# A change to a kernel

A Trainium2 kernel in raw Bass. Each change is traced through the code before it is run; then its result is given, and at the end why.

## The inputs

From the reference program:

~~~python
D_MODEL = 1024
BATCH = 1
SEQ = 512
DEPTH = 1
DEC_BATCH = 8
DEC_SEQ = 4
PAST_LEN = 4096
PAGE_SIZE = 128
W_MIX = 512
N_BRANCH = 4
RG_BLOCKS = 8
RG_BLOCK = W_MIX // RG_BLOCKS
RG_CONV = 4
RG_C = 8.0
CONF_CONV = 31
POOL_WINDOWS = (2, 4, 8, 16)
POOL_GROUPS = len(POOL_WINDOWS)
POOL_GW = W_MIX // POOL_GROUPS
POOL_BUF = max(POOL_WINDOWS) - 1
SC_CONV = 3
D_FF = -(-8 * D_MODEL // (3 * 256)) * 256
IN_COLS = 8 * W_MIX + N_BRANCH * D_MODEL
ALPHA = (2 * DEPTH) ** 0.25
BETA = (8 * DEPTH) ** -0.25
LN_EPS = 1e-5
kernel_name = "hybrid_rglru_conformer_pool_shortconv_decode_step"
~~~

The reference program's inputs, by name, type and shape:

~~~text
x_prompt: float32 [1, 512, 1024]
x_sample: float32 [8, 4, 1024]
state_rglru_h: float32 [1, 8, 512]
state_rglru_conv: float32 [1, 8, 3, 512]
state_conformer_conv: float32 [1, 8, 30, 512]
state_pool: float32 [1, 8, 15, 512]
state_shortconv: float32 [1, 8, 2, 512]
w_in: float32 [1, 1024, 8192]
rg_conv_w: float32 [1, 4, 512]
rg_conv_b: float32 [1, 512]
rg_w_a: float32 [1, 8, 64, 64]
rg_b_a: float32 [1, 512]
rg_w_x: float32 [1, 8, 64, 64]
rg_b_x: float32 [1, 512]
rg_lambda: float32 [1, 512]
cf_conv_w: float32 [1, 31, 512]
cf_conv_b: float32 [1, 512]
cf_ln_g: float32 [1, 512]
cf_ln_b: float32 [1, 512]
pool_w: float32 [1, 4, 128, 128]
pool_scale: float32 [1, 512]
sc_conv_w: float32 [1, 3, 512]
w_branch: float32 [1, 4, 512, 1024]
w_out: float32 [1, 1024, 1024]
ln1_g: float32 [1, 1024]
ln1_b: float32 [1, 1024]
w_ff_gate: float32 [1, 1024, 2816]
w_ff_up: float32 [1, 1024, 2816]
w_ff_down: float32 [1, 2816, 1024]
ln2_g: float32 [1, 1024]
ln2_b: float32 [1, 1024]
~~~

## The kernel

This version passes the check below. Parts that the changes do not touch are left out, as marked.

~~~python
from contextlib import ExitStack
import concourse.bass as bass
from concourse import mybir
F32 = mybir.dt.float32
F32R = mybir.dt.float32r
ALU = mybir.AluOpType
ACT = mybir.ActivationFunctionType
ds = bass.ds
P = 128
D = 1024
W = 512
SEQ = 512
B, T = 8, 4
NT = SEQ + B * T
HALF = NT // 2
FF = 2816
KD, KW, KF = D // P, W // P, FF // P
RING = 4
RG_TAPS, CF_TAPS, SC_TAPS, POOL_BUF = 4, 31, 3, 15
ALPHA = 2.0 ** 0.25
EPS = 1e-5
A_X, A_GATE, B_VAL, B_GATE, C_IN, D_B, D_C, D_H = range(8)
IN_ORDER = (B_VAL, B_GATE, D_C, D_H, D_B, C_IN, A_X, A_GATE)
GATE_COL = 8 * W
BRANCH_ORDER = (3, 2, 0, 1)
U_MIX = KW * 8
U_OUT = U_MIX + 4 * 2 * KD
U_FF = U_OUT + KD
U_DOWN = U_FF + 2 * KF
DOWN_SPLIT = (8, 8, KF - 16)
U_END = U_DOWN + 3 * KD
T_FF = U_OUT // 2
T_DOWN = T_FF + KF
M_CONV, M_SC, M_H = 0, B * (RG_TAPS - 1), B * (RG_TAPS - 1) + B * (SC_TAPS - 1)
V_RGW = M_H + B
V_RGB, V_BA, V_BX, V_LAM = V_RGW + 4, V_RGW + 5, V_RGW + 6, V_RGW + 7
V_CFW = V_RGW + 8
V_CFB = V_CFW + CF_TAPS
V_CFG, V_CFLB, V_PSC = V_CFB + 1, V_CFB + 2, V_CFB + 3
V_SCW = V_CFB + 4
M_ROWS = V_SCW + SC_TAPS
CONF_TAPS_1, CONF_TAPS_2 = 15, 28
class Chain:
    def __init__(self, eng, sem):
        self.eng, self.sem, self.base, self.local = eng, sem, 0, 0
        self.start = 0
    def link(self, ins):
        ins.then_inc(self.sem, 1)
        self.local += 1
        return self.base + self.local
    def after(self, value):
        self.eng.wait_ge(self.sem, value)
    def enter(self, i, per):
        self.start += self.local if isinstance(self.base, int) else 0
        self.base, self.local, self.per = i * per + self.start, 0, per
    def leave(self, count):
        assert self.local == self.per, (self.local, self.per)
        self.start += self.per * count
        self.base, self.local = self.start, 0
    def flush(self):
        self.start += self.local
        self.base, self.local = self.start, 0
def build(nc, i_, o_):
    with ExitStack() as ctx:
        def sem(name):
            return ctx.enter_context(nc.semaphore(name))
        CH = NT * 4
        base = (nc.sbuf_base + 63) // 64 * 64
        top = [base]
        def take(nbytes):
            at = top[0]
            top[0] += (nbytes + 31) // 32 * 32
            assert top[0] <= nc.sbuf_usable_end, (name_of[0], top[0], nc.sbuf_usable_end)
            return at
        name_of = [""]
        def at(name, shape, dt, offset):
            name_of[0] = name
            return nc.alloc_sbuf_tensor_at(name, shape, dt, offset=offset)
        def new(name, shape, dt):
            n = 4
            for s in shape[1:]:
                n *= s
            name_of[0] = name
            return at(name, shape, dt, take(n))
        x_hi = new("x_hi", [P, KD, NT], F32R)
        x_lo = new("x_lo", [P, KD, NT], F32R)
        raw = [new(f"raw{s}", [P, 8, P], F32) for s in range(RING)]
        w_hi = [new(f"w_hi{s}", [P, 8, P], F32R) for s in range(RING)]
        w_lo = [new(f"w_lo{s}", [P, 8, P], F32R) for s in range(RING)]
# ... lines 90 to 106 left out
        S = [at(f"scr{j}", [P, NT], F32, at_s + j * CH) for j in range(4)]
# ... lines 108 to 129 left out
        Y_D, Y_C, Y_A = y
# ... lines 131 to 144 left out
        NTILE = SEQ // P
# ... lines 146 to 160 left out
        PAD_A, PAD_B, PAD_C, PAD_D = RG_TAPS - 1, CF_TAPS - 1, POOL_BUF, SC_TAPS - 1
        t2 = [at_f]
        def pad(name, n, dt=F32):
            off = t2[0]
            t2[0] += (4 * n + 31) // 32 * 32
            assert t2[0] <= at_s + 4 * CH, name
            return at(name, [P, n], dt, off)
        def padded(w):
            return w + SEQ + B * (w + T)
# ... lines 170 to 178 left out
        main = ctx.enter_context(nc.psum_tensor("main", [P, 4, 512], F32))
        aux = ctx.enter_context(nc.psum_tensor("aux", [P, 4, 512], F32))
        def slot(s):
            return main[:, 2 * s:2 * s + 2, 0:HALF]
        def aslot(s):
            return aux[:, 2 * s:2 * s + 2, 0:HALF]
        def halves(ap):
            return ap.rearrange("p (h n) -> p h n", h=2)
        def steps(ap):
            return ap.rearrange("p (b t) -> p b t", b=B)
        def pr(buf, w, first, n=SEQ):
            return buf[:, first:first + n]
        def sa(buf, w, first, n=T, b0=0, b1=B):
            return steps(buf[:, w + SEQ:w + SEQ + B * (w + T)])[:, b0:b1, first:first + n]
# ... lines 193 to 195 left out
        sm_landed = sem("sm_landed")
        sm_hi_ready, sm_lo_ready = sem("sm_hi_ready"), sem("sm_lo_ready")
        consts = sem("consts")
        ident_ready = sem("ident_ready")
# ... lines 200 to 203 left out
        raw_landed = [sem(f"raw_landed{s}") for s in range(RING)]
        w_hi_ready, w_lo_ready = sem("w_hi_ready"), sem("w_lo_ready")
        unit_done = sem("unit_done")
        tile_out = [sem("tile_out0"), sem("tile_out1")]
# ... lines 208 to 246 left out
        def rows2(ap):
            return ap.rearrange("a b w -> (a b) w")
        def rows3(ap):
            return ap.rearrange("a b r w -> (a b r) w")
        block = ctx.enter_context(nc.Block())
        @block.sync
        def _(sp):
            nc.disable_value_cache = True
            def unit(u, s, src):
                if not (isinstance(u, int) and u < RING):
                    sp.wait_ge(w_lo_ready, u - (RING - 1))
                sp.dma_start(raw[s][:, 0:src.shape[1], :], src).then_inc(raw_landed[s], 16)
            def in_col(idx, c):
                return w_in[:, :, ds(IN_ORDER[idx] * W + c * P, P)]
# ... lines 261 to 295 left out
            sp.dma_start(sm_raw[:, 2 * KW:3 * KW, :],
                         i_["pool_w"].rearrange("a g i j -> i (a g) j")).then_inc(sm_landed, 16)
            with sp.Fori(1, KW - 1 + 1) as c_1:
                c = c_1 - 1
                for idx in range(RING, 8):
# ... lines 301 to 305 left out
            for q, n in enumerate(BRANCH_ORDER):
                with sp.Fori(1, KD // 2 + 1) as i_1:
                    i = i_1 - 1
                    for mm in range(2):
                        u = i * 4 + (U_MIX + 16 * q + 2 * mm)
                        unit(u, 2 * mm, w_in[:, :, ds(i * (2 * P) + (GATE_COL + D * n + P * mm), P)])
                        unit(u + 1, 2 * mm + 1, w_br[:, n * KW:(n + 1) * KW, ds(i * (2 * P) + P * mm, P)])
            sp.wait_ge(h_copied, 1)
            sp.dma_start(rows2(o_["prompt_h"]), h_rows[0:1, :]).then_inc(stored, 16)
            sp.dma_start(rows2(o_["sample_h"]), h_rows[1:1 + B, :]).then_inc(stored, 16)
            with sp.Fori(1, KD // RING + 1) as i_1:
                i = i_1 - 1
                for m in range(RING):
                    unit(i * RING + (U_OUT + m), m, w_out[:, :, ds(i * (RING * P) + m * P, P)])
            with sp.Fori(1, KF // 2 + 1) as i_1:
                i = i_1 - 1
                for mm in range(2):
# ... lines 323 to 326 left out
            for dst, name in ((g_row, "ln2_g"), (b_row, "ln2_b")):
                sp.dma_start(dst[:, :], i_[name].to_broadcast([P, D])).then_inc(row_vecs, 16)
            with sp.Fori(1, KD // 4 + 1) as i_1:
                i = i_1 - 1
                for m in range(4):
# ... lines 332 to 348 left out
        def _(pool):
# ... lines 350 to 365 left out
            pool.memset(d_b[:, 0:1], 0.0).then_inc(db_used, 1)
            def lo(u, s, n):
                pool.wait_ge(w_hi_ready, u + 1)
                pool.tensor_tensor(w_lo[s][:, 0:n, :], raw[s][:, 0:n, :], w_hi[s][:, 0:n, :].bitcast(F32),
                                   ALU.subtract).then_inc(w_lo_ready, 1)
            for u in range(RING):
                lo(u, u, 8)
            pool.wait_ge(sm_hi_ready, 1)
            pool.tensor_tensor(sm_lo[:, :, :], sm_raw[:, :, :], sm_hi[:, :, :].bitcast(F32),
                               ALU.subtract).then_inc(sm_lo_ready, 1)
            own = Chain(pool, pool_own)
            link, after = own.link, own.after
            n = SEQ + PAD_C
            def parts(buf):
                return buf[:, 0:n], sa(buf, PAD_C, 0, PAD_C + T)
            def window_step(c, step):
                if step == 0:
                    pool.wait_ge(tails_taken, c + 1)
                    after(link(pool.tensor_copy(sa(cin_pad, PAD_C, 0, PAD_C), steps(poolT[:, c, :]))))
                    pool.wait_ge(tile_out[1], c * 4 + 4)
                sh, lost = 1 << step, (2 << step) - 1
                src = cin_pad if step == 0 else win[(step - 1) % 2]
                (d0, d1), (s0, s1) = parts(win[step % 2]), parts(src)
                link(pool.tensor_tensor(d0[:, lost:n], s0[:, lost:n], s0[:, lost - sh:n - sh], ALU.add))
                m_ = PAD_C + T
                after(link(pool.tensor_tensor(d1[:, :, lost:m_], s1[:, :, lost:m_], s1[:, :, lost - sh:m_ - sh],
                                              ALU.add)))
            def window_mean(c):
                w, m = win[c % 2], win[(c + 1) % 2]
                by = 1.0 / (2 << c)
                link(pool.tensor_scalar(m[:, POOL_BUF:SEQ], w[:, PAD_C + POOL_BUF:PAD_C + SEQ], by, None,
                                        ALU.mult))
                link(pool.tensor_scalar(steps(m[:, SEQ:NT]), sa(w, PAD_C, PAD_C), by, None, ALU.mult))
                after(link(pool.tensor_tensor(m[:, 0:POOL_BUF], w[:, PAD_C:2 * PAD_C], inv_count[:, c, :],
                                              ALU.mult)))
                link(pool.tensor_tensor(m[:, 0:SEQ], m[:, 0:SEQ], cin_pad[:, PAD_C:PAD_C + SEQ], ALU.subtract))
                pool.tensor_tensor(steps(m[:, SEQ:NT]), steps(m[:, SEQ:NT]), sa(cin_pad, PAD_C, PAD_C),
                                   ALU.subtract).then_inc(cin_used, 1)
                pool.wait_ge(cin_used, c + 2)
                after(link(pool.tensor_copy(Y_C[:, c, :], m[:, 0:NT])))
                pool.tensor_tensor(Y_C[:, c + KW, :], m[:, 0:NT], Y_C[:, c, :].bitcast(F32), ALU.subtract)\
                    .then_inc(yc_made, 1)
                pool.wait_ge(yc_made, c + 1)
            for c in range(KW):
                for j in range(8):
                    u = RING + 8 * c + j
                    lo(u, u % RING, 8 if u < U_MIX else (8, KW)[u % 2])
                    if j == 5:
                        window_step(c, 0)
                        if c >= 1:
                            window_step(c, 1)
                    if j == 6:
                        for step in range(2, c + 1):
                            window_step(c, step)
                    if j == 7:
                        window_mean(c)
            with pool.Fori(1, 16 // RING) as i:
                for u in range(RING):
                    lo(i * RING + (U_MIX + u), u, (8, KW)[u % 2])
            pool.wait_ge(bsq_ready, 1)
            after(link(pool.tensor_tensor(bsq[:, 0, :], bsq[:, 0, :], bsq[:, 1, :], ALU.add)))
            link(pool.tensor_tensor(bsq[:, 0, :], bsq[:, 0, :], bsq[:, 2, :], ALU.add))
            after(link(pool.tensor_tensor(bsq[:, 1, :], bconv[:, 0, :], bconv[:, 1, :], ALU.add)))
            link(pool.tensor_tensor(bsq[:, 0, :], bsq[:, 0, :], bsq[:, 3, :], ALU.add))
            after(link(pool.tensor_tensor(bsq[:, 1, :], bsq[:, 1, :], bconv[:, 2, :], ALU.add)))
            pool.tensor_tensor(bsq[:, 1, :], bsq[:, 1, :], bconv[:, 3, :], ALU.add).then_inc(bsq_summed, 1)
            with pool.Fori(16 // RING, (U_OUT - U_MIX) // RING) as i:
                for u in range(RING):
                    lo(i * RING + (U_MIX + u), u, (8, KW)[u % 2])
            def lo_to(u, dst, src_hi, s):
                pool.wait_ge(w_hi_ready, u + 1)
                pool.tensor_tensor(dst[:, :, :], raw[s][:, :, :], src_hi[:, :, :].bitcast(F32),
                                   ALU.subtract).then_inc(w_lo_ready, 1)
            def add_square(h, m):
                pool.wait_ge(rsq_ready, h * KD + m + 1)
                if m == 1:
                    if h == 1:
                        pool.wait_ge(stat_done, 1)
                    pool.tensor_tensor(acc_q[:, :], rsq0[:, :], rsq1[:, :], ALU.add).then_inc(sq_summed, 1)
                else:
                    pool.tensor_tensor(acc_q[:, :], acc_q[:, :], rsq[m % 2][:, :], ALU.add)\
                        .then_inc(sq_summed, 1)
                pool.wait_ge(sq_summed, h * (KD - 2) + m)
            def x1_lo(h, k):
                cols = slice(h * HALF, (h + 1) * HALF)
                pool.wait_ge(x1_hi_ready, h * KD + k + 1)
                pool.tensor_tensor(x_lo[:, k, cols], merged[:, k, cols], x_hi[:, k, cols].bitcast(F32),
                                   ALU.subtract).then_inc(x1_lo_ready, 1)
            for u in range(RING):
                lo(U_OUT + u, u, 8)
            for m in range(KD - 1):
                if m < RING:
# ... lines 458 to 460 left out
            for m in range(KD - 1):
# ... lines 462 to 466 left out
                if m < RING - 2:
                    lo(U_FF + m, m, 8)
            for m in range(RING - 2, RING):
                lo(U_FF + m, m, 8)
            for k in range(KD):
                x1_lo(1, k)
            with pool.Fori(1, 2 * KF // RING) as i:
                for u in range(RING):
                    lo(i * RING + (U_FF + u), u, 8)
            with pool.Fori(0, KD // 4) as i:
                for j in range(12):
                    lo(i * 12 + (U_DOWN + j), j % RING, DOWN_SPLIT[j % 3])
            pool.wait_ge(row_vecs, 32)
            for n, (j, cols) in enumerate(((1, slice(0, D)), (3, slice(D // 2, D)))):
# ... lines 481 to 486 left out
        def _(act):
            def hi(u, s):
                act.wait_ge(raw_landed[s], (u // RING) * 16 + 16 if isinstance(u, int) else u_quot(u, s))
                act.activation(w_hi[s][:, :, :], raw[s][:, :, :], ACT.Copy).then_inc(w_hi_ready, 1)
            def u_quot(u, s):
                return (u - s) * (16 // RING) + 16
# ... lines 493 to 501 left out
            for g in range(2):
                act.wait_ge(turned, KD + 3 + g)
                act.activation(confT[:, 2 * g:2 * g + 2, :],
                               aux[:, 1 + g, 0:480].rearrange("p (c n) -> p c n", c=2), ACT.Copy)\
                   .then_inc(conf_ready if g == 0 else tile_out[1], 1)
            act.wait_ge(turned, KD + 5)
            act.activation(poolT[:, :, :], aux[:, 3, 0:480].rearrange("p (c n) -> p c n", c=KW), ACT.Copy)\
# ... lines 509 to 515 left out
            def in_tile(idx, c):
# ... lines 517 to 531 left out
                elif kind in (C_IN, A_X):
                    buf, w, used = ((cin_pad, PAD_C, cin_used) if kind == C_IN
                                    else (ax_pad, PAD_A, ax_used))
                    act.wait_ge(used, c + 1)
                    act.wait_ge(tails_taken, c + 1)
# ... lines 537 to 544 left out
            def pack_tails(c):
                act.wait_ge(cin_used, c + 2)
                act.wait_ge(ax_used, c + 2)
                for (buf, w, n0, n1) in ((glu_pad, PAD_B, 0, 240), (cin_pad, PAD_C, 240, 360),
                                         (ax_pad, PAD_A, 360, 384), (dch_pad, PAD_D, 384, 400)):
                    ins = act.activation(steps(packed[:, n0:n1]), sa(buf, w, T, w), ACT.Copy)
                ins.then_inc(rows_packed, 1)
# ... lines 552 to 568 left out
            for idx in range(2):
                in_tile(idx, 0)
            with act.Fori(0, KW - 1) as c:
                for idx in range(2, 8):
                    in_tile(idx, c)
# ... lines 574 to 579 left out
            def gate(u, s, mm):
                act.wait_ge(unit_done, u + 1)
                act.activation(halves(sig[mm][:, :]), slot(0), ACT.Sigmoid).then_inc(tile_out[0], 1)
                hi(u + RING, s)
            def used(u, s):
                act.wait_ge(unit_done, u + 1)
                hi(u + RING, s)
# ... lines 587 to 599 left out
            def pairs(q, i, tails=False, jobs=False, deviation=False):
                u = i * 4 + (U_MIX + 16 * q)
                gate(u, 0, 0)
                if tails:
# ... lines 604 to 623 left out
            pairs(0, 0, tails=True)
            act.wait_ge(tile_out[1], U_MIX // 2 + 2)
            act.activation(bsq[:, :, :], bconv[:, :, :], ACT.Square).then_inc(bsq_ready, 1)
            act.wait_ge(tails_stored, 1 + 9 * 16 * KW)
# ... lines 628 to 638 left out
            for q in range(1, 4):
                with act.Fori(1 if q == 1 else 0, KD // 2) as i:
                    pairs(q, i)
                if q == 2:
                    act.wait_ge(h_turned, 1)
                    act.activation(h_rows[:, :], aux[0:1 + B, 0, :], ACT.Copy).then_inc(h_copied, 1)
            def square(h, m):
                act.wait_ge(r_ready, h * KD + m + 1)
                if m >= 2:
                    act.wait_ge(sq_summed, h * (KD - 2) + max(1, m - 2))
                elif h == 1 and m == 0:
                    act.wait_ge(sq_summed, KD - 2)
                elif h == 1:
                    act.wait_ge(stat_done, 1)
                act.activation(rsq[m % 2][:, :], merged[:, m, h * HALF:(h + 1) * HALF], ACT.Square)\
                   .then_inc(rsq_ready, 1)
            def std(h):
                act.wait_ge(var_ready, h + 1)
                act.activation(std_h[:, :], std_h[:, :], ACT.Sqrt).then_inc(std_ready, 1)
            def affine(h, chunks):
                def part(buf, k):
                    return buf[:, k, h * HALF:(h + 1) * HALF]
                def x1_hi(k):
                    act.wait_ge(affine_ready, h * KD + k + 1)
                    act.activation(part(x_hi, k), part(merged, k), ACT.Copy).then_inc(x1_hi_ready, 1)
# ... lines 664 to 670 left out
            for m in range(KD):
                if m < RING:
                    act.wait_ge(raw_landed[m], ((U_OUT + RING) // RING) * 16 + 16)
                    act.activation(wx_hi[m][:, :, :], raw[m][:, :, :], ACT.Copy).then_inc(w_hi_ready, 1)
                square(0, m)
            for m in range(KD):
# ... lines 677 to 686 left out
            def ff_pair(i, mm, gate_slot):
                u = i * 4 + (U_FF + 2 * mm)
                act.wait_ge(unit_done, u + 1)
                act.activation(halves(S[mm][:, :]), gate_slot, ACT.Silu).then_inc(tile_out[0], 1)
                hi(u + RING, 2 * mm)
                used(u + 1, 2 * mm + 1)
                act.wait_ge(tile_out[1], i * 2 + (T_FF + mm + 2))
                act.activation(h_hi[:, i * 2 + mm, :], S[2 + mm][:, :], ACT.Copy).then_inc(hid_hi_ready, 1)
            for mm in range(2):
                ff_pair(0, mm, (slot, aslot)[mm](0))
            with act.Fori(1, KF // 2) as i:
                for mm in range(2):
                    ff_pair(i, mm, slot(0))
            def rows(m):
                act.wait_ge(rows_turned, m + 1)
                act.activation(r_tok[:, :, m * P:m * P + P],
                               aux[:, m % 2, :].rearrange("p (j n) -> p j n", j=NTILE), ACT.Copy)
                act.activation(rs_tok[:, m * P:m * P + P], aux[0:B * T, 2 + m % 2, 0:P], ACT.Copy)\
                   .then_inc(rows_out, 1)
# ... lines 706 to 729 left out
        def _(pe):
            def passes(ps, pairs, last):
                n = len(pairs)
                for k, (wh, wl, xh, xl) in enumerate(pairs):
                    for j, (w, x) in enumerate(((wl, xh), (wh, xl), (wh, xh))):
                        for h in range(2):
                            mm = pe.matmul(ps[:, h, :], w, x[:, h * HALF:(h + 1) * HALF],
                                           start=(k == 0 and j == 0), stop=(last and k == n - 1 and j == 2))
                return mm
            def unit(u, s, xs, ps_slot, first=True, last=True, n0=0, ready=None):
                pe.wait_ge(w_lo_ready, u + 1)
                n = len(xs)
                for k, (xh, xl) in enumerate(xs):
                    if ready:
                        pe.wait_ge(ready, n0 + k + 1)
                    for j, (w, x) in enumerate(((w_lo, xh), (w_hi, xl), (w_hi, xh))):
                        for h in range(2):
                            mm = pe.matmul(slot(ps_slot)[:, h, :], w[s][:, k, :],
# ... lines 748 to 768 left out
            def in_tile(idx, c):
                pe.wait_ge(tile_out[idx % 2], c * 4 + (idx // 2 + 1))
                unit(c * 8 + idx, idx % RING, x_in, idx % 2)
# ... lines 772 to 795 left out
            def turn_tails(c):
                pe.wait_ge(ax_used, c + 2)
                pe.wait_ge(tails_out, c + 1)
                for j, (buf, w) in enumerate(((ax_pad, PAD_A), (glu_pad, PAD_B), (cin_pad, PAD_C),
                                              (dch_pad, PAD_D))):
                    pe.transpose(aux[0:30, 1, j * P:j * P + P], buf[:, w + SEQ - 30:w + SEQ], ident[:, :])
                pe.wait_ge(rows_packed, c + 1)
                for j in range(3):
                    pe.transpose(aux[0:120, 0, j * P:j * P + P], packed[:, 120 * j:120 * j + 120], ident[:, :])
                pe.transpose(aux[0:24, 2, 0:P], packed[:, 360:384], ident[:, :])
                pe.transpose(aux[0:16, 2, P:2 * P], packed[:, 384:400], ident[:, :])\
                  .then_inc(tails_taken, 1)
            with pe.Fori(0, KW - 1) as c:
                for idx in range(2, 8):
                    in_tile(idx, c)
# ... lines 811 to 815 left out
            def side(j):
                if j == 0:
                    pe.wait_ge(sm_lo_ready, 1)
                if j < KW:
                    c, t, src = j, 2 * KW + j, Y_C
                    pe.wait_ge(yc_made, c + 1)
                else:
                    c = (j - KW) // 2
                    t, src = ((j - KW) % 2) * KW + c, Y_A
# ... lines 825 to 829 left out
            def b_sums():
                pe.wait_ge(bsq_summed, 1)
                for s, src in ((0, bsq[:, 1, :]), (1, bsq[:, 0, :])):
                    pe.wait_ge(side_out, 3 * KW - 1 + s)
                    for h in range(2):
                        mm = pe.matmul(aslot(s)[:, h, :], ones[:, :], src[:, h * HALF:(h + 1) * HALF],
                                       start=True, stop=True)
                    mm.then_inc(side_done, 1)
            def pairs(q, i, xs, branch_ready, tails=False, jobs=False, deviation=False):
                for mm_ in range(2):
                    u = i * 4 + (U_MIX + 16 * q + 2 * mm_)
                    t2_ = i * 2 + ((U_MIX + 16 * q) // 2 + mm_ + 1)
                    pe.wait_ge(tile_out[0], t2_)
                    unit(u, 2 * mm_, x_in, 0)
# ... lines 844 to 854 left out
            for q in range(4):
# ... lines 856 to 866 left out
                if q == 1:
                    pairs(1, 0, xs, branch_ready, deviation=True)
                with pe.Fori(1 if q == 1 else 0, KD // 2) as i:
                    pairs(q, i, xs, branch_ready)
            def half_unit(hi_w, lo_w, xs, bank, h, ready=None, n0=0, first=True, last=True):
                cols = slice(h * HALF, (h + 1) * HALF)
                for k, (xh, xl) in enumerate(xs):
                    if ready:
                        pe.wait_ge(ready, n0 + k + 1)
                    for j, (w, x) in enumerate(((lo_w, xh), (hi_w, xl), (hi_w, xh))):
                        mm = pe.matmul(bank, w[:, k, :], x[:, cols], start=(first and k == 0 and j == 0),
                                       stop=(last and k == len(xs) - 1 and j == 2))
                return mm
            def sums(h):
                pe.wait_ge(acc_ready, h + 1)
                pe.wait_ge(sq_summed, (h + 1) * (KD - 2))
                b0, b1 = aux[:, 2 * h, 0:HALF], aux[:, 2 * h + 1, 0:HALF]
                pe.matmul(b0, ones[:, :], acc_r[:, :], start=True, stop=False)
                pe.matmul(b1, ones[:, :], acc_q[:, :], start=True, stop=False)
                pe.wait_ge(r_ready, (h + 1) * KD)
                pe.matmul(b0, ones[:, :], merged[:, KD - 1, h * HALF:(h + 1) * HALF], start=False, stop=True)
                pe.wait_ge(rsq_ready, (h + 1) * KD)
                pe.matmul(b1, ones[:, :], rsq[(KD - 1) % 2][:, :], start=False, stop=True)\
                  .then_inc(stat_done, 1)
# ... lines 891 to 893 left out
            for h in range(2):
                for m in range(KD):
# ... lines 896 to 898 left out
                    if h == 0:
                        pe.wait_ge(w_lo_ready, U_OUT + m + 1)
                    w = (w_hi[m], w_lo[m]) if m < RING else (wx_hi[m - RING], wx_lo[m - RING])
                    half_unit(*w, xs, main[:, step % 4, 0:HALF], h,
                              ready=merged_ready if step == 0 else None)\
                        .then_inc((half_done, unit_done)[h], 1)
                    if step == KD:
                        sums(0)
            for h in range(2):
                for j in range(4):
                    if h == 0:
                        pe.wait_ge(w_lo_ready, U_FF + j + 1)
                        if j < 2:
                            pe.wait_ge(half_out, 2 * KD - 3 + 2 * j)
                    elif j < 2:
                        pe.wait_ge(half_out, 2 * KD - 2 + 2 * j)
                    if j >= 2:
                        pe.wait_ge(var_ready, 1 if j == 2 else 2)
                    bank = (main, aux)[j // 2][:, 2 * (j % 2) + h, 0:HALF]
                    mm = half_unit(w_hi[j], w_lo[j], x_in, bank, h,
                                   ready=x1_lo_ready if j == 0 else None, n0=h * KD)
                    if h == 1:
                        mm.then_inc(unit_done, 1)
                    if h == 0 and j == 0:
                        sums(1)
            with pe.Fori(0, KF // 2 - 1) as i:
                for j in range(2):
                    t2_ = i * 2 + (T_FF + 3 + j)
# ... lines 927 to 930 left out
            def turn_rows(m):
                pe.wait_ge(r_ready, 2 * KD + m + 1)
                if m >= 2:
                    pe.wait_ge(rows_out, m - 1)
                r = S[m % 2]
                for j in range(NTILE):
                    pe.transpose(aux[:, m % 2, j * P:j * P + P], r[:, j * P:j * P + P], ident[:, :])
                pe.transpose(aux[0:B * T, 2 + m % 2, 0:P], r[:, SEQ:NT], ident[:, :]).then_inc(rows_turned, 1)
# ... lines 939 to 952 left out
            for h in range(2):
                k = 0
                for part, n in enumerate(DOWN_SPLIT):
                    u = U_END - 3 + part
                    if h == 0:
                        pe.wait_ge(w_lo_ready, u + 1)
                    mm = half_unit(w_hi[u % RING], w_lo[u % RING],
                                   [(h_hi[:, k + j, :], h_lo[:, k + j, :]) for j in range(n)],
                                   main[:, 2 + h, 0:HALF], h, first=(part == 0), last=(part == 2))
# ... lines 962 to 966 left out
                    if part == 0:
                        if h == 0:
                            turn_rows(KD - 2)
                        else:
                            pe.wait_ge(r_ready, 3 * KD)
                            pe.wait_ge(rows_out, KD - 2)
# ... lines 973 to 982 left out
        def _(ve):
            ch = Chain(ve, dve)
            link, after = ch.link, ch.after
            def vec(c, j):
                return miscT[:, c, j:j + 1]
            ve.wait_ge(x_hi_ready, 1)
            ve.tensor_tensor(x_lo[:, :, SEQ:NT], aux[:, 3, 0:256].rearrange("p (k n) -> p k n", k=KD),
                             x_hi[:, :, SEQ:NT].bitcast(F32), ALU.subtract).then_inc(x_lo_ready, 1)
            for k in range(KD):
                ve.wait_ge(x_hi_ready, k + 2)
                bank = (main, aux)[k // 4]
                ve.tensor_tensor(x_lo[:, k, 0:SEQ], bank[:, k % 4, :], x_hi[:, k, 0:SEQ].bitcast(F32),
                                 ALU.subtract).then_inc(x_lo_ready, 1)
            ve.wait_ge(turned, KD + 2)
            ve.tensor_copy(miscT[:, :, :], aux[:, 0, 0:KW * M_ROWS].rearrange("p (c n) -> p c n", c=KW))\
# ... lines 998 to 1000 left out
            lam = miscT[:, :, V_LAM:V_LAM + 1].rearrange("p c o -> p (c o)")
            after(link(ve.tensor_scalar(spv[:, 2, :], lam, -1.0, None, ALU.mult)))
            ve.tensor_tensor(spv[:, 0, :], lam, spv[:, 2, :], ALU.min).then_inc(lam_ready, 1)
            after(link(ve.tensor_scalar(spv[:, 3, :], spv[:, 2, :], 0.0, None, ALU.max)))
            ve.wait_ge(z_ready, 1)
            after(link(ve.tensor_scalar(spv[:, 4, :], spv[:, 1, :], 2.0, None, ALU.add)))
            after(link(ve.reciprocal(spv[:, 4, :], spv[:, 4, :])))
            after(link(ve.tensor_tensor(spv[:, 4, :], spv[:, 4, :], spv[:, 1, :], ALU.mult)))
            after(link(ve.tensor_tensor(spv[:, 5, :], spv[:, 4, :], spv[:, 4, :], ALU.mult)))
            after(link(ve.tensor_scalar(spv[:, 6, :], spv[:, 5, :], 1.0 / 17, None, ALU.mult)))
            for n in (15, 13, 11, 9, 7, 5, 3):
                after(link(ve.scalar_tensor_tensor(spv[:, 6, :], spv[:, 6, :], 1.0 / n, spv[:, 5, :],
                                                   ALU.add, ALU.mult)))
            after(link(ve.scalar_tensor_tensor(spv[:, 6, :], spv[:, 6, :], 1.0, spv[:, 4, :],
                                               ALU.add, ALU.mult)))
            after(link(ve.scalar_tensor_tensor(spv[:, 6, :], spv[:, 6, :], 2.0, spv[:, 3, :],
                                               ALU.mult, ALU.add)))
            after(link(ve.tensor_scalar(spv[:, 7, :], spv[:, 6, :], 4.0, None, ALU.mult)))
            ve.wait_ge(conf_ready, 1)
            ve.wait_ge(db_used, 1)
            def filter_taps(taps, src, w, out, out_s, weight, bias, state):
                for t in taps:
                    pin, sin = pr(src, w, t), sa(src, w, t)
                    if t == 0:
                        if bias is None:
                            state[0] = link(ve.tensor_scalar(out, pin, weight(0), None, ALU.mult))
                            state[1] = link(ve.tensor_scalar(out_s, sin, weight(0), None, ALU.mult))
                        else:
                            state[0] = link(ve.tensor_scalar(out, pin, weight(0), bias, ALU.mult, ALU.add))
                            state[1] = link(ve.tensor_scalar(out_s, sin, weight(0), bias, ALU.mult, ALU.add))
                    else:
                        after(state[0])
                        state[0] = link(ve.scalar_tensor_tensor(out, pin, weight(t), out, ALU.mult, ALU.add))
                        after(state[1])
                        state[1] = link(ve.scalar_tensor_tensor(out_s, sin, weight(t), out_s,
                                                                ALU.mult, ALU.add))
            def split(src, hi_ap, lo_ap):
                after(link(ve.tensor_copy(hi_ap, src)))
                return ve.tensor_tensor(lo_ap, src, hi_ap.bitcast(F32), ALU.subtract)
            with ve.Fori(0, KW) as c:
                ch.enter(c, PER_IN)
                ve.wait_ge(tails_taken, c + 1)
                link(ve.tensor_copy(sa(glu_pad, PAD_B, 0, PAD_B), steps(confT[:, c, :])))
                ve.wait_ge(tile_out[1], c * 4 + 2)
                ve.wait_ge(tile_out[0], c * 4 + 2)
                link(ve.tensor_tensor(glu_pad[:, PAD_B:PAD_B + SEQ], b_val[:, 0:SEQ], b_sig[:, 0:SEQ],
                                      ALU.mult))
                ve.tensor_tensor(sa(glu_pad, PAD_B, PAD_B), steps(b_val[:, SEQ:NT]), steps(b_sig[:, SEQ:NT]),
                                 ALU.mult).then_inc(glu_made, 1)
                ve.wait_ge(glu_made, c + 2)
                st_b = [None, None]
                conv_b = (glu_pad, PAD_B, bconv[:, c, 0:SEQ], steps(bconv[:, c, SEQ:NT]),
                          lambda t: vec(c, V_CFW + t), vec(c, V_CFB), st_b)
                filter_taps(range(0, CONF_TAPS_1), *conv_b)
                link(ve.tensor_copy(sa(dch_pad, PAD_D, 0, PAD_D), steps(miscT[:, c, M_SC:M_H])))
                ve.wait_ge(tile_out[0], c * 4 + 3)
                ve.wait_ge(unit_done, c * 8 + 4)
                dh = slot(1)
                link(ve.tensor_tensor(dch_pad[:, PAD_D:PAD_D + HALF], dh[:, 0, :], d_c[:, 0:HALF], ALU.mult))
                link(ve.tensor_tensor(dch_pad[:, PAD_D + HALF:PAD_D + SEQ], dh[:, 1, 0:SEQ - HALF],
                                      d_c[:, HALF:SEQ], ALU.mult))
                ve.tensor_tensor(sa(dch_pad, PAD_D, PAD_D), steps(dh[:, 1, SEQ - HALF:HALF]),
                                 steps(d_c[:, SEQ:NT]), ALU.mult).then_inc(tile_out[1], 1)
                ve.wait_ge(tile_out[1], c * 4 + 3)
                st_d = [None, None]
                filter_taps(range(SC_TAPS), dch_pad, PAD_D, acc[:, 0:SEQ], steps(acc[:, SEQ:NT]),
                            lambda t: vec(c, V_SCW + t), None, st_d)
                ve.wait_ge(tile_out[0], c * 4 + 4)
                after(st_d[1])
                ve.tensor_tensor(acc[:, :], acc[:, :], d_b[:, :], ALU.mult).then_inc(db_used, 1)
                ve.wait_ge(db_used, c + 2)
                split(acc[:, :], Y_D[:, c, :], Y_D[:, c + KW, :]).then_inc(yd_ready, 1)
                filter_taps(range(CONF_TAPS_1, CONF_TAPS_2), *conv_b)
                link(ve.tensor_copy(sa(ax_pad, PAD_A, 0, PAD_A), steps(miscT[:, c, M_CONV:M_SC])))
                ve.wait_ge(tile_out[0], c * 4 + 5)
                ve.wait_ge(yd_ready, c + 1)
                after(ch.base + ch.local)
                st_a = [None, None]
                filter_taps(range(RG_TAPS), ax_pad, PAD_A, xc[:, c, 0:SEQ], steps(xc[:, c, SEQ:NT]),
                            lambda t: vec(c, V_RGW + t), vec(c, V_RGB), st_a)
                after(st_a[1])
                after(link(ve.tensor_copy(Y_A[:, c, :], xc[:, c, :])))
                ve.tensor_tensor(Y_A[:, c + KW, :], xc[:, c, :], Y_A[:, c, :].bitcast(F32), ALU.subtract)\
                  .then_inc(ax_used, 1)
                filter_taps(range(CONF_TAPS_2, CF_TAPS), *conv_b)
                after(st_b[1])
            ch.leave(KW)
            def product(q, i, mm):
                u = i * 4 + (U_MIX + 16 * q + 2 * mm)
                ve.wait_ge(tile_out[0], i * 2 + ((U_MIX + 16 * q) // 2 + mm + 2))
                ve.wait_ge(unit_done, u + 2)
                m = i * 2 + mm
                if q == 0:
                    ve.tensor_tensor(halves(merged[:, m, :]), slot(1), halves(sig[mm][:, :]), ALU.mult)\
                      .then_inc(tile_out[1], 1)
                    return
                ve.tensor_tensor(halves(prod[:, :]), slot(1), halves(sig[mm][:, :]), ALU.mult)\
                  .then_inc(tile_out[1], 1)
                ve.wait_ge(tile_out[1], i * 2 + ((U_MIX + 16 * q) // 2 + mm + 2))
                v = link(ve.tensor_tensor(merged[:, m, :], merged[:, m, :], prod[:, :], ALU.add))
                after(v)
                if q == 3:
                    split(merged[:, m, :], Y_C[:, m, :], Y_A[:, m, :]).then_inc(merged_ready, 1)
            def recurrence(c):
                s_d, s_a, s_b, s_x = S
                after(link(ve.tensor_scalar(s_d[:, :], th[:, c, :], 1.0, None, ALU.add)))
                after(link(ve.reciprocal(s_d[:, :], s_d[:, :])))
                link(ve.tensor_scalar(s_a[:, :], s_d[:, :], 2.0, -1.0, ALU.mult, ALU.add))
                link(ve.tensor_tensor(s_b[:, :], sq_th[:, c, :], s_d[:, :], ALU.mult))
                after(link(ve.scalar_tensor_tensor(s_x[:, :], igate[:, c, :], 2.0, xc[:, c, :],
                                                   ALU.mult, ALU.mult)))
                after(link(ve.tensor_tensor(s_b[:, :], s_b[:, :], s_x[:, :], ALU.mult)))
                a0 = steps(s_a[:, SEQ:NT])[:, :, 0:1].rearrange("p b o -> p (b o)")
                b0 = steps(s_b[:, SEQ:NT])[:, :, 0:1].rearrange("p b o -> p (b o)")
                after(link(ve.tensor_tensor(s_x[:, 0:B], a0, miscT[:, c, M_H:M_H + B], ALU.mult)))
                link(ve.tensor_tensor(b0, b0, s_x[:, 0:B], ALU.add))
                after(link(ve.tensor_scalar(a0, a0, 0.0, None, ALU.mult)))
                after(link(ve.tensor_tensor_scan(s_x[:, :], s_a[:, :], s_b[:, :], 0.0, ALU.mult, ALU.add)))
                link(ve.tensor_copy(h_last[:, c, 0:1], s_x[:, SEQ - 1:SEQ]))
                link(ve.tensor_copy(h_last[:, c, 1:1 + B],
                                    steps(s_x[:, SEQ:NT])[:, :, T - 1:T].rearrange("p b o -> p (b o)")))
                after(link(ve.tensor_tensor(s_b[:, :], s_x[:, :], agate[:, c, :], ALU.mult)))
                after(link(ve.tensor_scalar(Y_A[:, c, :], s_b[:, :], 1.0, None, ALU.mult)))
                ve.tensor_tensor(Y_A[:, c + KW, :], s_b[:, :], Y_A[:, c, :].bitcast(F32), ALU.subtract)\
                    .then_inc(ya_ready, 1)
                ve.wait_ge(ya_ready, c + 1)
            def statistics(n, mean, var, prod2, sem_out):
                link(ve.tensor_scalar(halves(mean[:, :]), aslot(0), 1.0 / n, None, ALU.mult))
                after(ch.base + ch.local)
                after(link(ve.tensor_tensor(prod2[:, :], mean[:, :], mean[:, :], ALU.mult)))
                after(link(ve.scalar_tensor_tensor(halves(var[:, :]), aslot(1), 1.0 / n, halves(prod2[:, :]),
                                                   ALU.mult, ALU.subtract)))
                ve.tensor_scalar(var[:, :], var[:, :], 0.0, EPS, ALU.max, ALU.add).then_inc(sem_out, 1)
            ve.wait_ge(tails_taken, KW + 1)
            ve.wait_ge(yc_made, KW)
            for i in range(KD // 2):
                for mm in range(2):
                    product(0, i, mm)
                if i == 1:
                    for c in range(KW):
                        ve.wait_ge(yc_ready, c + 1)
                        ve.tensor_tensor(Y_C[:, c + KW, :], pool_t[:, c, :], Y_C[:, c, :].bitcast(F32),
                                         ALU.subtract).then_inc(yc_split, 1)
            for q in range(1, 4):
                if q == 1:
                    ve.wait_ge(side_done, 3 * KW + 2)
                    statistics(W, b_mean, b_std, b_tmp, bvar_ready)
                if q == 2:
                    ve.wait_ge(bstd_ready, 1)
                    after(link(ve.reciprocal(b_std[:, :], b_std[:, :])))
                ch.flush()
                with ve.Fori(0, KD // 2) as i:
                    ch.enter(i, (0, 2 + PER_REC, 2 + PER_B, 4)[q])
                    if q == 2:
                        t = bconv[:, i, :]
                        after(link(ve.tensor_tensor(t, t, b_mean[:, :], ALU.subtract)))
                        after(link(ve.tensor_tensor(t, t, b_std[:, :], ALU.mult)))
                        ve.tensor_scalar(S[2][:, :], t, vec(i, V_CFG), vec(i, V_CFLB), ALU.mult, ALU.add)\
# ... lines 1159 to 1165 left out
                    if q == 2:
                        ve.wait_ge(bsig_ready, i + 1)
                        after(link(ve.tensor_tensor(bconv[:, i, :], S[2][:, :], S[3][:, :], ALU.mult)))
                        split(bconv[:, i, :], Y_D[:, i, :], Y_D[:, i + KW, :]).then_inc(yb_ready, 1)
                ch.leave(KD // 2)
            def residual(m, u_done, t_val, n0, out):
                ve.wait_ge(unit_done, u_done)
                ve.scalar_tensor_tensor(halves(S[2][:, :]), halves(x_lo[:, m, :].bitcast(F32)), ALPHA,
                                        slot(m % 2), ALU.mult, ALU.add).then_inc(tile_out[m % 2], 1)
                ve.wait_ge(tile_out[m % 2], t_val)
                ve.scalar_tensor_tensor(out, x_hi[:, m, :].bitcast(F32), ALPHA, S[2][:, :],
                                        ALU.mult, ALU.add).then_inc(r_ready, 1)
                ve.wait_ge(r_ready, n0 + m + 1)
            def residual_half(h, m):
# ... lines 1180 to 1187 left out
                if 1 <= m < KD - 1:
                    if h == 1 and m == 1:
                        ve.wait_ge(stat_done, 1)
                    before = merged[:, 0, cols] if m == 1 else acc_r[:, :]
                    ins = ve.tensor_tensor(acc_r[:, :], before, merged[:, m, cols], ALU.add)
                    if m == KD - 2:
                        ins.then_inc(acc_ready, 1)
                    else:
                        after(link(ins))
            def half_statistics(h):
                ve.wait_ge(stat_done, h + 1)
                b0, b1 = aux[:, 2 * h, 0:HALF], aux[:, 2 * h + 1, 0:HALF]
                after(link(ve.tensor_scalar(mean_h[:, :], b0, 1.0 / D, None, ALU.mult)))
                after(link(ve.tensor_tensor(tmp_h[:, :], mean_h[:, :], mean_h[:, :], ALU.mult)))
                after(link(ve.scalar_tensor_tensor(std_h[:, :], b1, 1.0 / D, tmp_h[:, :],
                                                   ALU.mult, ALU.subtract)))
                ve.tensor_scalar(std_h[:, :], std_h[:, :], 0.0, EPS, ALU.max, ALU.add).then_inc(var_ready, 1)
            def inverse(h):
                ve.wait_ge(std_ready, h + 1)
                after(link(ve.reciprocal(std_h[:, :], std_h[:, :])))
            def normalise(h, chunks):
                def part(k):
                    return merged[:, k, h * HALF:(h + 1) * HALF]
                centred = link(ve.tensor_tensor(part(chunks[0]), part(chunks[0]), mean_h[:, :], ALU.subtract))
                for k in chunks:
                    now = centred
                    if k != chunks[-1]:
                        centred = link(ve.tensor_tensor(part(k + 1), part(k + 1), mean_h[:, :], ALU.subtract))
                    after(now)
                    ve.tensor_tensor(part(k), part(k), std_h[:, :], ALU.mult).then_inc(norm_ready, 1)
# ... lines 1218 to 1230 left out
            ve.wait_ge(norm_ready, 2 * KD)
            ch.flush()
            def ff_product(i, mm, up_slot):
                f = i * 2 + mm
                ve.wait_ge(tile_out[0], i * 2 + (T_FF + mm + 2))
                ve.wait_ge(unit_done, i * 4 + (U_FF + 2 * mm + 2))
                ve.tensor_tensor(halves(S[2 + mm][:, :]), up_slot, halves(S[mm][:, :]), ALU.mult)\
                  .then_inc(tile_out[1], 1)
                ve.wait_ge(tile_out[1], i * 2 + (T_FF + mm + 2))
                ve.wait_ge(hid_hi_ready, f + 1)
                ve.tensor_tensor(h_lo[:, f, :], S[2 + mm][:, :], h_hi[:, f, :].bitcast(F32), ALU.subtract)\
                  .then_inc(hid_lo_ready, 1)
                ve.wait_ge(hid_lo_ready, f + 1)
            for mm in range(2):
                ff_product(0, mm, (slot, aslot)[mm](1))
            with ve.Fori(1, KF // 2) as i:
                for mm in range(2):
                    ff_product(i, mm, slot(1))
            def row_statistics(m):
                ve.wait_ge(rows_out, m + 1)
                for j in range(NTILE):
                    link(ve.bn_stats(bn[:, j, m, :], r_tok[:, j, m * P:m * P + P]))
                link(ve.bn_stats(bn[0:B * T, NTILE, m, :], rs_tok[:, m * P:m * P + P]))
# ... lines 1254 to 1259 left out
            def residual_last(h):
                cols = slice(h * HALF, (h + 1) * HALF)
                ve.scalar_tensor_tensor(S[2][:, cols], x_lo[:, KD - 1, cols].bitcast(F32), ALPHA,
                                        main[:, 2 + h, 0:HALF], ALU.mult, ALU.add).then_inc(last_out, 1)
                ve.wait_ge(last_out, h + 1)
                ve.scalar_tensor_tensor(S[1][:, cols], x_hi[:, KD - 1, cols].bitcast(F32), ALPHA, S[2][:, cols],
                                        ALU.mult, ALU.add).then_inc(r_ready, 1)
            def last_statistics(h, j0, j1):
                ve.wait_ge(rows_out, KD + h)
                for j in range(j0, j1):
                    q = P if j < NTILE else B * T
                    t = r_tok[:, j, D - P:D] if j < NTILE else rs_tok[:, D - P:D]
                    link(ve.bn_stats(bn[0:q, j, KD - 1, :], t))
                after(ch.base + ch.local)
                for j in range(j0, j1):
                    q = P if j < NTILE else B * T
                    ins = ve.bn_aggr(bn_mv[0:q, j, :], bn[0:q, j, :, :].rearrange("p k s -> p (k s)"))
                    if j < j1 - 1:
                        link(ins)
                ins.then_inc(bn_var, 1)
                ve.wait_ge(bn_std, h + 1)
                after(link(ve.reciprocal(bn_rs[:, j0:j1, 0:1], bn_rs[:, j0:j1, 0:1])))
                ve.scalar_tensor_tensor(bn_rs[:, j0:j1, 1:2], bn_mv[:, j0:j1, 0:1], -1.0,
                                        bn_rs[:, j0:j1, 0:1], ALU.mult, ALU.mult).then_inc(bn_scale, 1)
                ve.wait_ge(bn_scale, h + 1)
            def finish(t, q, j, cols):
                after(link(ve.scalar_tensor_tensor(t, t, bn_mv[0:q, j, 0:1], g_row[0:q, cols],
                                                   ALU.subtract, ALU.mult)))
                ve.scalar_tensor_tensor(t, t, bn_rs[0:q, j, 0:1], b_row[0:q, cols], ALU.mult, ALU.add)\
                  .then_inc(rows_ready, 1)
            ve.wait_ge(rows_turned, KD - 2)
            ve.wait_ge(last_half, 1)
            residual_last(0)
            row_statistics(KD - 2)
            ve.wait_ge(bn_zero, 1)
            last_statistics(0, 0, 2)
            ve.wait_ge(row_vecs, 32)
            finish(r_tok[:, 0, :], P, 0, slice(0, D))
            ve.wait_ge(unit_done, U_END)
            residual_last(1)
            last_statistics(1, 2, NTILE + 1)
            finish(r_tok[:, 2, :], P, 2, slice(0, D))
            finish(rs_tok[:, :], B * T, NTILE, slice(0, D))
            finish(r_tok[:, 3, 0:D // 2], P, 3, slice(0, D // 2))
N_SMALL = 21
PER_IN = 84
PER_REC = 14
PER_B = 4
_INS = ["x_prompt", "x_sample", "state_rglru_h", "state_rglru_conv", "state_conformer_conv", "state_pool",
        "state_shortconv", "w_in", "rg_conv_w", "rg_conv_b", "rg_w_a", "rg_b_a", "rg_w_x", "rg_b_x",
        "rg_lambda", "cf_conv_w", "cf_conv_b", "cf_ln_g", "cf_ln_b", "pool_w", "pool_scale", "sc_conv_w",
        "w_branch", "w_out", "ln1_g", "ln1_b", "w_ff_gate", "w_ff_up", "w_ff_down", "ln2_g", "ln2_b"]
_OUTS = [("y_prompt", (1, SEQ, D)), ("y_sample", (B, T, D)),
         ("prompt_h", (1, 1, W)), ("prompt_rgc", (1, 1, 3, W)), ("prompt_cf", (1, 1, 30, W)),
         ("prompt_pool", (1, 1, 15, W)), ("prompt_sc", (1, 1, 2, W)),
         ("sample_h", (1, B, W)), ("sample_rgc", (1, B, 3, W)), ("sample_cf", (1, B, 30, W)),
         ("sample_pool", (1, B, 15, W)), ("sample_sc", (1, B, 2, W))]
def kernel(**inputs):
    import numpy as _np
    import concourse.bacc as _bacc
    from concourse.bass_utils import run_bass_kernel_spmd as _run
    nc = _bacc.Bacc("TRN2", target_bir_lowering=False, num_devices=1, dynamic_dma_scratch_size=1024)
    arrays, ins, outs = {}, {}, {}
    for name in _INS:
        a = _np.ascontiguousarray(inputs[name])
        arrays[f"in_{name}"] = a
        ins[name] = nc.dram_tensor(f"in_{name}", a.shape, mybir.dt.from_np(a.dtype), kind="ExternalInput").ap()
    for name, shape in _OUTS:
        outs[name] = nc.dram_tensor(f"out_{name}", shape, F32, kind="ExternalOutput").ap()
    build(nc, ins, outs)
    r = _run(nc, [arrays], core_ids=[0])
    return tuple(r.results[0][f"out_{name}"] for name, _ in _OUTS)
~~~

## The check

Each version is built for the chip and then run in the instruction-level simulator with its race detector on. The run must end, and the outputs must be finite and agree with the reference within bounds. A version can fail by a data race, a semaphore race, a deadlock, NaN or inf, wrong values, a read of memory that it has not written, or a refusal by the build. The simulator fills memory that was never written with NaN and refuses most reads of bytes that still belong to an earlier tile. The race detector takes semaphore waits and drains, with what follows from them, as order. Queue order serves between TensorE's matmuls and transposes, except in the row-tile case below; on another engine it does not order a compute instruction's write after an earlier compute instruction's read, whatever the distance. It also counts as data races, when nothing orders them, two engines on one PSUM bank and 32-partition quadrant, reads included; two matmuls from different row tiles of one tiling mode into one bank and quadrant; and two Pool instructions in which different Q7 cores both read or both write the same 16 partitions, the cores being counted from each operand's start partition. A wait on an engine's compute instruction covers its earlier compute instructions. Most reads of SBUF or PSUM bytes last written under another tensor's name are refused, padding included.

## Change 1, to the kernel above

~~~diff
--- before.py
+++ after.py
@@ -409,7 +409,10 @@
             for c in range(KW):
                 for j in range(8):
                     u = RING + 8 * c + j
-                    lo(u, u % RING, 8 if u < U_MIX else (8, KW)[u % 2])
+                    if u == U_MIX:
+                        pool.wait_ge(w_lo_ready, U_MIX)
+                    if u >= U_MIX:
+                        lo(u, u % RING, (8, KW)[u % 2])
                     if j == 5:
                         window_step(c, 0)
                         if c >= 1:
@@ -1037,8 +1040,13 @@
             def split(src, hi_ap, lo_ap):
                 after(link(ve.tensor_copy(hi_ap, src)))
                 return ve.tensor_tensor(lo_ap, src, hi_ap.bitcast(F32), ALU.subtract)
-            with ve.Fori(0, KW) as c:
-                ch.enter(c, PER_IN)
+            def lo(u):
+                if RING <= u < U_MIX:
+                    s = u % RING
+                    ve.wait_ge(w_hi_ready, u + 1)
+                    ve.tensor_tensor(w_lo[s][:, :, :], raw[s][:, :, :], w_hi[s][:, :, :].bitcast(F32),
+                                     ALU.subtract).then_inc(w_lo_ready, 1)
+            for c in range(KW):
                 ve.wait_ge(tails_taken, c + 1)
                 link(ve.tensor_copy(sa(glu_pad, PAD_B, 0, PAD_B), steps(confT[:, c, :])))
                 ve.wait_ge(tile_out[1], c * 4 + 2)
@@ -1051,7 +1059,12 @@
                 st_b = [None, None]
                 conv_b = (glu_pad, PAD_B, bconv[:, c, 0:SEQ], steps(bconv[:, c, SEQ:NT]),
                           lambda t: vec(c, V_CFW + t), vec(c, V_CFB), st_b)
-                filter_taps(range(0, CONF_TAPS_1), *conv_b)
+                lo(8 * c + 4)
+                filter_taps(range(0, 3), *conv_b)
+                lo(8 * c + 5)
+                filter_taps(range(3, 9), *conv_b)
+                lo(8 * c + 6)
+                filter_taps(range(9, CONF_TAPS_1), *conv_b)
                 link(ve.tensor_copy(sa(dch_pad, PAD_D, 0, PAD_D), steps(miscT[:, c, M_SC:M_H])))
                 ve.wait_ge(tile_out[0], c * 4 + 3)
                 ve.wait_ge(unit_done, c * 8 + 4)
@@ -1062,6 +1075,7 @@
                 ve.tensor_tensor(sa(dch_pad, PAD_D, PAD_D), steps(dh[:, 1, SEQ - HALF:HALF]),
                                  steps(d_c[:, SEQ:NT]), ALU.mult).then_inc(tile_out[1], 1)
                 ve.wait_ge(tile_out[1], c * 4 + 3)
+                lo(8 * c + 7)
                 st_d = [None, None]
                 filter_taps(range(SC_TAPS), dch_pad, PAD_D, acc[:, 0:SEQ], steps(acc[:, SEQ:NT]),
                             lambda t: vec(c, V_SCW + t), None, st_d)
@@ -1070,7 +1084,10 @@
                 ve.tensor_tensor(acc[:, :], acc[:, :], d_b[:, :], ALU.mult).then_inc(db_used, 1)
                 ve.wait_ge(db_used, c + 2)
                 split(acc[:, :], Y_D[:, c, :], Y_D[:, c + KW, :]).then_inc(yd_ready, 1)
-                filter_taps(range(CONF_TAPS_1, CONF_TAPS_2), *conv_b)
+                lo(8 * c + 8)
+                filter_taps(range(CONF_TAPS_1, 21), *conv_b)
+                lo(8 * c + 9)
+                filter_taps(range(21, CONF_TAPS_2), *conv_b)
                 link(ve.tensor_copy(sa(ax_pad, PAD_A, 0, PAD_A), steps(miscT[:, c, M_CONV:M_SC])))
                 ve.wait_ge(tile_out[0], c * 4 + 5)
                 ve.wait_ge(yd_ready, c + 1)
@@ -1082,9 +1099,11 @@
                 after(link(ve.tensor_copy(Y_A[:, c, :], xc[:, c, :])))
                 ve.tensor_tensor(Y_A[:, c + KW, :], xc[:, c, :], Y_A[:, c, :].bitcast(F32), ALU.subtract)\
                   .then_inc(ax_used, 1)
+                lo(8 * c + 10)
                 filter_taps(range(CONF_TAPS_2, CF_TAPS), *conv_b)
+                lo(8 * c + 11)
                 after(st_b[1])
-            ch.leave(KW)
+            ch.flush()
             def product(q, i, mm):
                 u = i * 4 + (U_MIX + 16 * q + 2 * mm)
                 ve.wait_ge(tile_out[0], i * 2 + ((U_MIX + 16 * q) // 2 + mm + 2))
@@ -1302,7 +1321,6 @@
             finish(rs_tok[:, :], B * T, NTILE, slice(0, D))
             finish(r_tok[:, 3, 0:D // 2], P, 3, slice(0, D // 2))
 N_SMALL = 21
-PER_IN = 84
 PER_REC = 14
 PER_B = 4
 _INS = ["x_prompt", "x_sample", "state_rglru_h", "state_rglru_conv", "state_conformer_conv", "state_pool",
~~~

### Trace

1. Hunks in order.
   - Pool loop: `lo(u, …)` now runs only for u >= U_MIX, with `pool.wait_ge(w_lo_ready, U_MIX)` at u == U_MIX. Touches w_lo, raw, w_hi and semaphores w_hi_ready, w_lo_ready.
   - Vector: a new `lo(u)` for RING <= u < U_MIX. `ve.Fori(0, KW)` with `ch.enter` becomes a Python loop.
   - Vector: calls lo(8c+4) to lo(8c+11), with the 31 conformer taps divided 0-3, 3-9, 9-15, 15-21, 21-28, 28-31.
   - `ch.leave(KW)` becomes `ch.flush()`, and PER_IN goes.

2. Coverage. U_MIX = 4*8 = 32. Vector at c=0 does 4..11, at c=1 12..19, at c=2 20..27, at c=3 28..31; its calls for 32..35 do nothing. Pool does 0..3 in its first loop and, at c=3 with j=4..7, 32..35. Odd units there use KW and even ones 8, as before. Each unit from 0 to 35 is made exactly once. Units 4..31 all have 8 chunks, so the whole-tile operand in the new function has the right size.

3. Does the chain count survive unrolling? Before the loop `ch.base` is the integer 0 and `local` counts the setup links. `link` returns base+local, so the values continue monotonically. `after(ch.base + ch.local)` is an integer. `flush` adds local to start and sets base to start, after which the later `enter` adds local 0. The new `lo` does not link into the chain, so no count shifts. `vec(c, j)` and the slices take integer c. PER_IN had no other printed use. Closed.

4. Operands. `raw[s]` is F32, `w_hi[s]` is bitcast to F32, and w_lo is F32R in SBUF; all start at partition 0, so no quadrant mismatch arises. VectorE may take two SBUF inputs. `x_lo` is already written by the same kind of instruction with an F32R output. Legal.

5. Slot reuse. Does `lo(4)` overwrite w_lo[0] while PE reads unit 0? `ve.wait_ge(w_hi_ready, 5)` needs ACT's hi(4). ACT issues hi(u+RING) after unit_done in the printed helpers; in_tile is partly left out. hi(4) itself overwrites w_hi[0], which PE also reads, so the same order is required there already. raw[0] is reloaded only after w_lo_ready reaches u-3, for instance 5 for unit 8, which is lo(4) finishing if increments arrive in unit order. That proviso needs its own step.

6. Deadlock, c=0. lo(4), lo(5) and lo(6) need hi after units 0, 1 and 2, which need w_lo counts 1, 2 and 3. lo(7) needs unit 3, whose PSUM slot Vector evacuates just before with `.then_inc(tile_out[1], 1)`. lo(8) needs unit 4, count 5, made. lo(9) needs unit 5, count 6, made. lo(10) needs unit 6, count 7; lo(11) needs unit 7, count 8. None needs a later Vector instruction.
   At c=1 lo(12) needs unit 8, count 9, made at c=0. At c=3 the last, lo(31), needs unit 27 and comes after Vector frees that tile. Pool's wait for 32 then clears, and lo(32) needs unit 28. Pool's earlier window work does not depend on it for c<3. No cycle in the printed lines.

7. Pool's removed waits. `window_step(c, 0)` still waits for tails_taken c+1 before the head copy and for tile_out[1] >= 4c+4 before reading cin_pad. At c=0 the latter is 4: initial 1, idx 1, Vector's idx 3, ACT's idx 5. Its later operations use the own chain, cin_used and yc_made. The layout of the win and Y buffers is left out, so nothing further can be drawn from it.

8. Who increments w_lo_ready, and in what order? Formerly Pool alone, so count n meant lo(n-1) was finished. Now Pool gives 0..3, Vector 4..31, Pool 32 on. The return handover is ordered: Pool waits for 32 before lo(32), and Vector makes no more. The forward handover has no such line. What does Vector's lo(4) stand behind?

9. Vector before lo(4), c=0: `conf_ready`, `db_used` 1, `tails_taken` 1, `tile_out[1]` 2, `tile_out[0]` 2, `glu_made` 2, then w_hi_ready 5.
   - `db_used` 1 comes from the Pool memset, which precedes Pool's first lo.
   - tile_out counts of 2 mean that tiles 0 and 1 were evacuated, so PE passed `pe.wait_ge(w_lo_ready, u + 1)` for u=0 and 1, that is, count 2: lo(0) and lo(1).
   - w_hi_ready 5 means hi(0..4), which is ACT work. hi(4) needs raw unit 4, and SP issued that after `w_lo_ready, u - (RING - 1)` = 1.
   Nothing in these waits covers Pool's lo(2) or lo(3), each of which itself waits only for w_hi_ready 3 and 4.

10. Could that be closed by Pool's queue? Pool is a different engine, and the Trainium skill's overview says the engines run in parallel and synchronise only through semaphores. Time makes lo(2) and lo(3) likely to finish early, yet likelihood is not order. Step 5's proviso is therefore not met: with count 2, Vector's lo(4) may raise w_lo_ready to 3 while Pool's lo(2) is unfinished.

11. Consequence. PE's unit 2 waits for w_lo_ready >= 3, unit 3 for 4; SP's unit 6 waits for 3 and overwrites raw[2]. Either Pool's lo(2) or Vector's lo(4) can meet the third count. PE could then read w_lo[2] before Pool writes it. Two unordered increments from different engines serve one counted wait, which is a semaphore race. On a usual schedule the values would still be right, so the objection comes from the detector.

12. Remaining places. Among Vector's own increments 5..32, queue order gives each count a single meaning. Pool's tail is ordered by the 32 wait. Left-out setup lines could hold an order that puts lo(3) before Vector's loop, but no printed wait there concerns Pool's lo.

13. Forecast: the first handover of w_lo_ready from Pool to Vector is unordered, while the return one is guarded. A semaphore race is expected to be reported, ahead of any data race on w_lo[2], w_lo[3], raw[2] or raw[3]. Deadlock, wrong values and a build refusal found no support.

Verdict before the run: it fails with a semaphore race (chance of passing: 24 in 100).

### Result

The version failed with a semaphore race.

~~~text
SemaphoreRace: DVE (I-6578) increments semaphore 124:w_lo_ready from 4 to 5 and is not ordered after SP (I-8075)'s wait for it >= 3, which can be met by Pool (I-1033) (incremented it to 3) and also by this update: on hardware the wait may pass after either.
~~~

## Trying a fix

Steps 9 to 11 found it: DVE (I-6578) is Vector's lo(4), raising w_lo_ready from 4 to 5; Pool (I-1033) is lo(2), counted by SP (I-8075)'s wait for 3. While both engines raise `w_lo_ready`, a repair must order Vector's first increment after Pool's lo(3).

~~~diff
--- before.py
+++ after.py
@@ -1043,4 +1043,6 @@
             def lo(u):
                 if RING <= u < U_MIX:
+                    if u == RING:
+                        ve.wait_ge(w_lo_ready, RING)
                     s = u % RING
                     ve.wait_ge(w_hi_ready, u + 1)
~~~

Count 4 can come only from Pool's four increments, so Vector's fifth is then ordered after every increment that waits for 1 to 4 count. The new wait adds no cycle: lo(4) already needs w_hi_ready 5, and Pool's lo(3) needs only 4. The return wait for 32 stands. The remaining risk is a data race in the left-out layout, since Pool's window steps lost their w_hi_ready waits; their printed waits appear sufficient. Chance of passing: 85 in 100.

The patched version failed with a data race.

~~~text
RaceCondition: Single-core race (core 0)
WRITE(y2_82) without proper synchronization with prior op READ(sm_raw_133) which is Pool instruction #81, but this WRITE is only synchronized with Pool instructions through #80.
Prior Instruction I-1037 :  PL TensorTensor wait:S[sm_hi_ready]>=1 out=[dt.float32r@sm_lo_87_set:[[1536, 128], [1, 1536]]] in=[dt.float32@sm_raw_133_set:[[1536, 128], [1, 1536]], dt.float32@sm_hi_86_set:[[1536, 128], [1, 1536]]] op=AluOpType.subtract  update:S[sm_lo_ready]++1
Current Instruction I-6743 : DVE TensorCopy wait:S[dve_steps]>=94 out=[dt.float32r@y2_82_set:[[4352, 128], [1, 544]]] in=[dt.float32@xc_83_set:[[2176, 128], [1, 544]]]  update:S[dve_steps]++1
~~~

### A second try, on top of the first

The first fault is gone; a second that it hid now shows. DVE I-6743 copies xc into y2_82, whose bytes overlap sm_raw_133, while Pool I-1037, instruction #81, may still read sm_raw. DVE is ordered only through #80, evidently lo(3), which the new wait for w_lo_ready 4 covers. Before the change Pool made lo(4) after the sm_lo subtraction, so a count of 5 carried that read's end through PE to Vector's tile_out[0] wait. Change 1 moved lo(4) to Vector and dropped that order. A wait for sm_lo_ready 1 supplies it. Placed before Vector's lo(4), rather than only at the Y_A copy, it restores the old meaning of count 5 for every engine and, through tile_out[1], for Pool's own later writes.

~~~diff
--- before.py
+++ after.py
@@ -1045,4 +1045,5 @@
                     if u == RING:
                         ve.wait_ge(w_lo_ready, RING)
+                        ve.wait_ge(sm_lo_ready, 1)
                     s = u % RING
                     ve.wait_ge(w_hi_ready, u + 1)
~~~

The wait covers Pool's read of sm_raw before Vector writes Y_A. In the original, lo(4) already stood behind that subtraction in Pool's queue, so a deadlock is unlikely, although the lines that make sm_hi are left out. sm_lo_ready has one printed increment, so no count is ambiguous. The remaining risk is another order that Pool's old interleaving gave: from c=1 on, cin_used, tails_taken and yc_made appear to replace it. Chance of passing: 82 in 100.

The patched version passed the check.

The run confirms that both faults are gone under the check; nothing was run on a chip. The patch cures them and gives up the overlap of Vector's `lo(4)` with Pool's `sm_lo` subtraction. "for Pool's own later writes" is too wide: the head copy into `cin_pad` at c = 0 stands before Pool's `tile_out[1]` wait. By the check's rule that a wait on an engine's compute instruction covers its earlier compute instructions, the wait for `sm_lo_ready` covers Pool's `lo(0)` to `lo(3)` as well; it was not run alone.

## Why change 1 failed

The first rule stands behind the check's message: an increment that a wait did not count, but that could also meet it, has to be ordered after that wait, or after the increments that it counted. Before change 1 Pool alone raised `w_lo_ready`, so count n meant that `lo(n-1)` was done.

The second rule is the check's account of order: a write over bytes that another engine reads needs a chain of waits or drains from the read's end. Pool's queue used to be a link of that chain, since the `sm_lo` subtraction stood before `lo(4)`. PE's unit 6, which waits for count 7, and then Vector's wait for `tile_out[0]` 5 carried the order on to the `Y_A` copy.

The values could also go wrong on a chip, though none was run: the Trainium skill says engines synchronise only through semaphores, so SP could overwrite `raw[2]` before Pool reads it, or PE could read `w_lo[2]` early.

The trace in hindsight. The forecast was right. Steps 8 to 11 decided it: step 8 found the unguarded forward handover, step 9 showed that Vector's waits reach only count 2, and step 11 named SP's unit 6 waiting for 3, since 6 - 3 = 3.

The trace missed one thing. Steps 7 and 12 did not ask what else Pool's old counts from 5 up implied, namely that the `sm_lo` subtraction had finished reading `sm_raw`. The first try missed it too, looking for a data race in Pool's window steps; the second run's message showed it at Vector's `Y_A` copy.

The data races on slots 2 and 3 that step 13 named were not reported by any run. Step 5 rested partly on left-out lines of in_tile, and step 12 rightly kept the left-out setup lines open; the first result settles that they hold no order that helps.

To carry over. When work that raises a counting semaphore moves from one engine to another, check, in each direction of the handover, that each increment of the new engine is ordered after every wait that does not count it, or after the increments that such a wait counts, and ask what other work of the old engine its counts also proved finished.
